# A change to a kernel

A Trainium2 kernel in raw Bass for eight cores. Each change is traced through the code before it is run; then its result is given, and at the end why.

## The inputs

From the reference program:

~~~python
D_MODEL = 1024
BATCH = 4
SEQ = 4096
DEPTH = 1
N_META = 16
CONV_WIDTH = D_MODEL
CONV_KERNEL = 31
POOL_WIDTH = D_MODEL
POOL_WINDOWS = (2, 4, 8, 16)
N_POOL_GROUPS = len(POOL_WINDOWS)
POOL_GROUP_DIM = POOL_WIDTH // N_POOL_GROUPS
N_BRANCHES = 2
D_FF = int(math.ceil(8 * D_MODEL / 3 / 256) * 256)
D_IN = 2 * CONV_WIDTH + POOL_WIDTH + N_BRANCHES * D_MODEL
RMS_EPS = 1e-6
LN_EPS = 1e-5
kernel_name = "hybrid_conv_pool_gated_encoder_block"
def setup_inputs(seed: int = 0) -> dict:
    key = jax.random.key(seed)
    ks = jax.random.split(key, 24)
    f32 = jnp.float32
    L, D = DEPTH, D_MODEL
    def nrm(k, shape, fan_in):
        return jax.random.normal(k, shape, f32) * (fan_in ** -0.5)
    def gain(k, shape):
        return 1.0 + 0.05 * jax.random.normal(k, shape, f32)
    return {
        "x": jax.random.normal(ks[0], (BATCH, SEQ, D), f32),
        "meta_tokens": jax.random.normal(ks[1], (N_META, D), f32),
        "g_mix": gain(ks[2], (L, D)),
        "w_in": nrm(ks[3], (L, D, D_IN), D),
        "b_gate": 0.02 * jax.random.normal(ks[4], (L, N_BRANCHES * D), f32),
        "w_dw": nrm(ks[5], (L, CONV_KERNEL, CONV_WIDTH), CONV_KERNEL),
        "b_dw": 0.02 * jax.random.normal(ks[6], (L, CONV_WIDTH), f32),
        "ln_g": gain(ks[7], (L, CONV_WIDTH)),
        "ln_b": 0.02 * jax.random.normal(ks[8], (L, CONV_WIDTH), f32),
        "w_conv_out": nrm(ks[9], (L, CONV_WIDTH, D), CONV_WIDTH),
        "w_pool": nrm(ks[10], (L, N_POOL_GROUPS, POOL_GROUP_DIM, POOL_GROUP_DIM), POOL_GROUP_DIM),
        "pool_scale": gain(ks[11], (L, POOL_WIDTH)),
        "w_pool_out": nrm(ks[12], (L, POOL_WIDTH, D), POOL_WIDTH),
        "w_o": nrm(ks[13], (L, D, D), D),
        "g_ffn": gain(ks[14], (L, D)),
        "w_ffn_gate": nrm(ks[15], (L, D, D_FF), D),
        "w_ffn_up": nrm(ks[16], (L, D, D_FF), D),
        "w_ffn_down": nrm(ks[17], (L, D_FF, D), D_FF),
        "g_final": gain(ks[18], (D,)),
    }
~~~

## The kernel

This version passes the check below.

~~~python
import numpy as np
import ml_dtypes
import concourse.bass as bass
import concourse.mybir as mybir
from concourse.bass_utils import run_bass_kernel_spmd
F32 = mybir.dt.float32
BF16 = mybir.dt.bfloat16
ALU = mybir.AluOpType
AF = mybir.ActivationFunctionType
D = 1024
KC = 8
SEQ = 4096
BATCH = 4
NMETA = 16
DFF = 2816
NFC = DFF // 128
NCORES = 8
TOK = 2048
TT = 1024
NT = TOK // TT
NB = TT // 512
HALO = 15
EXT = TT + 2 * HALO + 1
REPW = EXT - 3
EXTP = 1056
XROWS = TOK + 2 * HALO + 1
WINS = (2, 4, 8, 16)
RMS_EPS = 1e-6
LN_EPS = 1e-5
GRAN = 64
PSUM_G0 = 10_000_000
RING = 26
UNIT = 1024
PC_BGA, PC_BGB, PC_BDW, PC_LNG, PC_LNB, PC_PSC = 0, 8, 16, 24, 32, 40
PC_COLS = 48
P1_STEPS = ["v0", "v1", "p6", "v2", "c0", "p7", "v3", "c1", "w3", "p4", "v4", "c2", "p5", "v5", "c3", "w2",
            "p2", "v6", "c4", "p3", "v7", "c5", "w1", "p0", "c6", "p1", "c7", "w0"]
P2_STEPS = ["G0", "G1", "P0", "P1", "G2", "P2", "Y0.0", "Y1.0", "Y2.0", "Y0.1", "Y1.1", "Y2.1"]
for _c in range(3, KC):
    P2_STEPS += [f"G{_c}", f"P{_c}", f"Y{_c}.0", f"Y{_c}.1"]
def unit_order():
    names = []
    for st in P1_STEPS:
        c = st[1:]
        if st[0] == "v":
            names += [f"val{c}", f"gate{c}"]
        elif st[0] == "p":
            names.append(f"pool{c}")
        elif st[0] == "c":
            names.append(f"cl{c}")
        elif st[0] == "w":
            names.append(f"wp{c}")
    for st in P2_STEPS:
        c = st[1:].split(".")[0]
        if st[0] == "G":
            names += [f"gA{c}", f"gB{c}"]
        elif st[0] == "P":
            names.append(f"po{c}")
        elif st[0] == "Y" and f"co{c}" not in names:
            names.append(f"co{c}")
    names += [f"wo{k}" for k in range(KC)]
    for f in range(NFC):
        names += [f"fg{f}", f"fu{f}"]
    names += [f"fd{h}_{t}" for h in range(2) for t in range(NFC // 2)]
    return names
UNITS = unit_order()
NU = len(UNITS)
class Prod:
    def __init__(self, sem, inc):
        self.sem = sem
        self.inc = inc
        self.count = 0
class Rec(Prod):
    def __init__(self, name, sem, is_pe=False):
        super().__init__(sem, 1)
        self.name = name
        self.is_pe = is_pe
        self.ops = []
        self.waited = {}
class Sched:
    def __init__(self, nc):
        self.nc = nc
        self.bases = {}
        self.lw = {}
        self.rd = {}
        self.gcache = {}
    def gran(self, ap):
        name = ap.tensor.name
        if name not in self.bases:
            return ()
        key = (name, ap.offset, tuple(ap.ap), str(ap.dtype))
        g = self.gcache.get(key)
        if g is not None:
            return g
        base = self.bases[name]
        esz = mybir.dt.size(ap.dtype)
        dims = [(int(s), int(c)) for (s, c) in list(ap.ap)[1:]]
        if not dims:
            dims = [(1, 1)]
        ls, lc = dims[-1]
        outer = dims[:-1]
        span = ((lc - 1) * abs(ls) + 1) * esz if ls != 0 else esz
        offs = [int(ap.offset) * esz]
        for (s, c) in outer:
            if s == 0 or c == 1:
                continue
            offs = [o + i * s * esz for o in offs for i in range(c)]
        gs = set()
        for o in offs:
            lo = (base + o)
            hi = lo + span
            gs.update(range(lo // GRAN, (hi - 1) // GRAN + 1))
        g = frozenset(gs)
        self.gcache[key] = g
        return g
    def _deps(self, rg, wg, prod, val):
        deps = {}
        def upd(p, v):
            if deps.get(p, 0) < v:
                deps[p] = v
        lw, rd = self.lw, self.rd
        for g in rg:
            w = lw.get(g)
            if w is not None:
                upd(*w)
        for g in wg:
            w = lw.get(g)
            if w is not None:
                upd(*w)
            r = rd.get(g)
            if r:
                for p, v in r.items():
                    upd(p, v)
        for g in rg:
            r = rd.get(g)
            if r is None:
                rd[g] = {prod: val}
            else:
                r[prod] = val
        for g in wg:
            lw[g] = (prod, val)
            rd[g] = None
        return deps
    def _waits(self, rec, deps):
        for p, v in deps.items():
            if p is rec:
                if rec.is_pe:
                    continue
                assert v <= rec.count, "self-dependency on unsignaled op"
            if rec.waited.get(p, 0) >= v:
                continue
            rec.waited[p] = v
            rec.ops.append(("wait", p.sem, v))
    def _sets(self, reads, writes, xr, xw):
        rg = set(xr)
        for a in reads:
            rg.update(self.gran(a))
        wg = set(xw)
        for a in writes:
            wg.update(self.gran(a))
        return rg, wg
    def op(self, rec, fn, reads, writes, signal=True, xr=(), xw=()):
        rg, wg = self._sets(reads, writes, xr, xw)
        deps = self._deps(rg, wg, rec, rec.count + 1)
        self._waits(rec, deps)
        rec.ops.append(("ins", fn, signal))
        if signal:
            rec.count += 1
    def dma(self, rec, dsem, out_ap, in_ap, xr=(), xw=(), val=None):
        rg, wg = self._sets([in_ap], [out_ap], xr, xw)
        if val is None:
            val = dsem.count + 16
        deps = self._deps(rg, wg, dsem, val)
        self._waits(rec, deps)
        rec.ops.append(("dma", out_ap, in_ap, dsem.sem))
        dsem.count += 16
    def wait_prod(self, rec, prod):
        if prod.count > 0 and rec.waited.get(prod, 0) < prod.count:
            rec.waited[prod] = prod.count
            rec.ops.append(("wait", prod.sem, prod.count))
def replay(e, rec):
    for o in rec.ops:
        if o[0] == "wait":
            e.wait_ge(o[1], o[2])
        elif o[0] == "ins":
            r = o[1](e)
            if o[2]:
                r.then_inc(rec.sem, 1)
        else:
            e.dma_start(out=o[1], in_=o[2]).then_inc(o[3], 16)
def build_nc():
    nc = bass.Bass("TRN2", target_bir_lowering=False)
    S = Sched(nc)
    xe = nc.dram_tensor("xe", [XROWS, D], F32, kind="ExternalInput")
    wst = nc.dram_tensor("wst", [NU, 128, UNIT], F32, kind="ExternalInput")
    pc_d = nc.dram_tensor("pc", [128, PC_COLS], F32, kind="ExternalInput")
    gb_d = nc.dram_tensor("gb", [128, 3 * D], F32, kind="ExternalInput")
    id_d = nc.dram_tensor("ident", [128, 128], BF16, kind="ExternalInput")
    ic_d = nc.dram_tensor("invc", [128, 32], F32, kind="ExternalInput")
    out_d = nc.dram_tensor("out", [TOK, D], F32, kind="ExternalOutput")
    base0 = (nc.sbuf_base + 63) // 64 * 64
    top = nc.sbuf_top
    def alloc_at(name, shape, dt, off):
        t = nc.alloc_sbuf_tensor_at(name, list(shape), dt, offset=off)
        S.bases[t.name] = off
        return t
    class Area:
        def __init__(self, start, end):
            self.cur = start
            self.end = end
        def get(self, name, shape, dt):
            size = int(np.prod(shape[1:])) * mybir.dt.size(dt)
            off = self.cur
            self.cur += (size + 63) // 64 * 64
            assert self.cur <= self.end, (name, self.cur, self.end)
            return alloc_at(name, shape, dt, off)
    fix = Area(base0, top)
    ring = [fix.get(f"wr{i}", [128, UNIT], BF16) for i in range(RING)]
    uT = fix.get("uT", [128, KC, EXTP], BF16)
    gb = fix.get("gb_s", [128, 3, D], F32)
    pc = fix.get("pc_s", [128, PC_COLS], F32)
    ident = fix.get("ident_s", [128, 128], BF16)
    ones = fix.get("ones_s", [128, 128], F32)
    nhalf = fix.get("nhalf_s", [128, 16], F32)
    lnst = fix.get("lnst", [128, 32], F32)
    invc = fix.get("invc_s", [128, 32], F32)
    NST = 12
    stats = fix.get("stats", [128, NST, 16], F32)
    tmp8 = fix.get("tmp8", [128, 16], F32)
    R0 = fix.cur
    ff = Area(R0, top)
    h1 = [ff.get(f"h1_{s}", [128, D], F32) for s in range(8)]
    vT = ff.get("vT", [128, KC, TT], BF16)
    f_start = ff.cur
    fT = ff.get("fT", [128, NFC, TT], BF16)
    f_end = ff.cur
    sgf = [ff.get(f"sgf{i}", [128, 512], F32) for i in range(2)]
    s_end = ff.cur
    xt = [ff.get(f"xt{i}", [128, D], F32) for i in range(3)]
    ub = [ff.get(f"ub{i}", [128, D], BF16) for i in range(2)]
    sqj = ff.get("sqj", [128, D], BF16)
    m0 = Area(R0, f_start)
    d_sb = m0.get("d_sb", [128, KC, NB, 512], F32)
    m2T = m0.get("m2T", [128, KC, TT], BF16)
    actT = alloc_at("actT", [128, KC, NB, 1024], BF16, R0)
    m1 = Area(f_start, f_end)
    aT = [m1.get(f"aT{i}", [128, EXTP], BF16) for i in range(3)]
    rep = [m1.get(f"rep{i}", [128, 4, EXTP], BF16) for i in range(2)]
    mT = [m1.get(f"mT{i}", [128, 2, TT], BF16) for i in range(2)]
    s1 = m1.get("s1", [128, EXTP], F32)
    s2 = m1.get("s2", [128, EXTP], F32)
    psb = m1.get("psb", [128, EXTP], F32)
    m1b = Area(f_end, s_end)
    sg = [m1b.get(f"sg{i}", [128, 512], F32) for i in range(2)]
    m1c = Area(s_end, s_end + 12288)
    acc_s = m1c.get("acc_s", [128, NB, 512], F32)
    acc_q = m1c.get("acc_q", [128, NB, 512], F32)
    sq = [m1c.get(f"sq{i}", [128, 512], F32) for i in range(2)]
    m2 = Area(f_start, s_end)
    mergedT = m2.get("mergedT", [128, KC, TT], BF16)
    sgA = [m2.get(f"sgA{i}", [128, 512], F32) for i in range(6)]
    sgB = [m2.get(f"sgB{i}", [128, 512], F32) for i in range(6)]
    tn = [m2.get(f"tn{i}", [128, 512], F32) for i in range(4)]
    psum = []
    for i in range(8):
        t = nc.alloc_psum_tensor(f"ps{i}", [128, 512], F32)
        S.bases[t.name] = PSUM_G0 * GRAN + i * 2048
        psum.append(t)
    psum_bf = [p.bitcast(BF16) for p in psum]
    bank = [0]
    def nb():
        b = bank[0]
        bank[0] = (b + 1) % 8
        return b
    def sem(name):
        return nc.alloc_semaphore(name)
    PE = Rec("pe", sem("s_pe"), is_pe=True)
    ACT = Rec("act", sem("s_act"))
    DVE = Rec("dve", sem("s_dve"))
    POOL = Rec("pool", sem("s_pool"))
    SP = Rec("sp", sem("s_sp"))
    gb_sem = [Prod(sem(f"d_gb{i}"), 16) for i in range(3)]
    cst = [Prod(sem(f"d_cst{i}"), 16) for i in range(3)]
    ring_sem = [Prod(sem(f"d_wr{i}"), 16) for i in range(RING)]
    xt_sem = [Prod(sem(f"d_xt{i}"), 16) for i in range(3)]
    xh_sem = [Prod(sem(f"d_xh{i}"), 16) for i in range(8)]
    out_sem = [Prod(sem(f"d_out{i}"), 16) for i in range(8)]
    rep_sem = [Prod(sem(f"d_rep{i}"), 16) for i in range(2)]
    def pcc(col, c):
        return pc[:, col + c:col + c + 1]
    seq = [n for _ in range(NT) for n in range(NU)]
    wstate = {"next": 0, "li": 0, "freed": 0}
    def unit_cols(n):
        return 512 if UNITS[n].startswith("wp") else UNIT
    def load_next():
        li = wstate["next"]
        n = seq[li]
        w = unit_cols(n)
        S.dma(POOL, ring_sem[li % RING], ring[li % RING][:, 0:w], wst.ap()[n][:, 0:w])
        wstate["next"] = li + 1
    def prefetch(limit=None):
        end = min(len(seq), wstate["freed"] + RING)
        if limit is not None:
            end = min(end, wstate["next"] + limit)
        while wstate["next"] < end:
            load_next()
    def take(name):
        li = wstate["li"]
        assert UNITS[seq[li]] == name, (UNITS[seq[li]], name)
        assert li < wstate["next"], name
        wstate["li"] = li + 1
        return ring[li % RING]
    def rel(k=1):
        wstate["freed"] += k
        prefetch()
    stat_i = [0]
    def stat_slot():
        i = stat_i[0]
        stat_i[0] = (i + 1) % NST
        return stats[:, i, :]
    def mm(out, lhsT, rhs, start, stop, signal):
        S.op(PE, lambda e: e.matmul(out, lhsT=lhsT, rhs=rhs, start=start, stop=stop),
             [lhsT, rhs], [out], signal=signal)
    def mm8(bk, w, rhs_of, n, cc=0):
        for k in range(KC):
            mm(psum[bk][:, 0:n], w[:, k * 128:(k + 1) * 128], rhs_of(k), k == 0, k == KC - 1, k == KC - 1)
    def rms_rstd(src, n):
        st = stat_slot()
        ms, rs, me = st[0:n, 0:1], st[0:n, 1:2], st[0:n, 2:3]
        S.op(ACT, lambda e: e.activation(out=sqj[0:n, :], in_=src, func=AF.Square, scale=1.0 / 32.0, accum_out=ms),
             [src], [sqj[0:n, :], ms])
        S.op(DVE, lambda e: e.tensor_scalar(out=me, in0=ms, scalar1=RMS_EPS, scalar2=None, op0=ALU.add), [ms], [me])
        S.op(POOL, lambda e: e.tensor_tensor(out=rs, in0=me, in1=nhalf[0:n, 0:1], op=ALU.pow), [me, nhalf[0:n, 0:1]], [rs])
        return rs
    def norm_chain(src, n, gidx, q):
        norm_scale(src, n, gidx, q, rms_rstd(src, n))
    def norm_scale(src, n, gidx, q, rs):
        u = ub[q][0:n, :]
        g_ap = gb[0:n, gidx, :]
        S.op(DVE, lambda e: e.scalar_tensor_tensor(out=u, in0=src, scalar=rs, in1=g_ap, op0=ALU.mult, op1=ALU.mult),
             [src, rs, g_ap], [u])
    def norm_transpose(n, dstT, col0, q, eng=None):
        b = nb()
        pb = psum_bf[b]
        idn = ident[0:n, 0:n]
        for k in range(KC):
            o = pb[:, k * 128:k * 128 + n]
            i_ = ub[q][0:n, k * 128:(k + 1) * 128]
            S.op(PE, lambda e, o=o, i_=i_: e.transpose(out=o, in_=i_, identity=idn), [i_, idn], [o],
                 signal=(k == KC - 1))
        src3 = pb[:].rearrange("p (k c) -> p k c", k=KC)[:, :, 0:n]
        dst3 = dstT[:, :, col0:col0 + n]
        if eng is DVE:
            S.op(DVE, lambda e: e.tensor_copy(out=dst3, in_=src3), [src3], [dst3])
        else:
            S.op(ACT, lambda e: e.activation(out=dst3, in_=src3, func=AF.Copy), [src3], [dst3])
    SUBS = [(r, min(128, EXT - r)) for r in range(0, EXT, 128)]
    xbuf = {}
    def s0_load(i, idx):
        r, n = SUBS[idx]
        row0 = i * TT + r
        if i == 0 and idx < 8:
            buf, sm = h1[idx], xh_sem[idx]
        else:
            buf, sm = xt[idx % 3], xt_sem[idx % 3]
        xbuf[(i, idx)] = buf
        S.dma(SP, sm, buf[0:n, :], xe.ap()[row0:row0 + n, :])
    def s0_chain(i, idx):
        r, n = SUBS[idx]
        norm_chain(xbuf[(i, idx)][0:n, :], n, 0, idx % 2)
    def s0_transpose(i, idx, eng=None):
        r, n = SUBS[idx]
        norm_transpose(n, uT, r, idx % 2, eng)
    COLS = [(0, 352), (352, 352), (704, 351)]
    vg_w = {}
    i_tile = [0]
    def vg_block(c, bi):
        if bi == 0:
            vg_w[c] = (take(f"val{c}"), take(f"gate{c}"))
        wv, wg = vg_w[c]
        c0, n = COLS[bi]
        bv, bg = nb(), nb()
        mm8(bg, wg, lambda k: uT[:, k, c0:c0 + n], n)
        mm8(bv, wv, lambda k: uT[:, k, c0:c0 + n], n)
        sgo = sg[bi % 2][:, 0:n]
        pgi, pvi = psum[bg][:, 0:n], psum[bv][:, 0:n]
        ao = aT[c % 3][:, c0:c0 + n]
        S.op(ACT, lambda e: e.activation(out=sgo, in_=pgi, func=AF.Tanh, scale=0.5), [pgi], [sgo])
        S.op(DVE, lambda e: e.scalar_tensor_tensor(out=ao, in0=sgo, scalar=1.0, in1=pvi, op0=ALU.add, op1=ALU.mult),
             [pvi, sgo], [ao])
    def im2col(c):
        st = c % 2
        tot = rep_sem[st].count + 16 * 16
        for s_ in range(4):
            for j in range(4):
                o = rep[st][32 * s_:32 * s_ + 32, j, 0:REPW]
                i_ = aT[c % 3][32 * j:32 * j + 32, s_:s_ + REPW]
                S.dma(SP, rep_sem[st], o, i_, val=tot)
    def vg_done(c):
        rel(2)
        if c < 2 and (i_tile[0], c) != (0, 0):
            im2col(c)
    def conv(c):
        st = c % 2
        bia = pcc(PC_BDW, c)
        cl = take(f"cl{c}")
        for b in range(NB):
            bc = nb()
            for q in range(8):
                for j in range(4):
                    o = psum[bc][32 * j:32 * j + 32, :]
                    lt = cl[:, (j * 8 + q) * 32:(j * 8 + q + 1) * 32]
                    r_ = rep[st][:, j, b * 512 + 4 * q:b * 512 + 4 * q + 512]
                    S.op(PE, lambda e, o=o, lt=lt, r_=r_, q=q, j=j: e.matmul(
                        o, lhsT=lt, rhs=r_, start=(q == 0), stop=(q == 7), tile_position=(0, 32 * j)),
                        [lt, r_], [o], signal=(q == 7 and j == 3))
            dso, pci = d_sb[:, c, b, :], psum[bc][:]
            S.op(ACT, lambda e, dso=dso, pci=pci: e.activation(out=dso, in_=pci, func=AF.Identity, bias=bia, scale=0.5),
                 [pci, bia], [dso])
            sqo = acc_q[:, b, :] if c == 0 else sq[b][:]
            S.op(ACT, lambda e, dso=dso, sqo=sqo: e.activation(out=sqo, in_=dso, func=AF.Square), [dso], [sqo])
            if c > 0:
                a_s, a_q = acc_s[:, b, :], acc_q[:, b, :]
                p_s = d_sb[:, 0, b, :] if c == 1 else a_s
                S.op(DVE, lambda e, a_s=a_s, p_s=p_s, dso=dso: e.tensor_tensor(out=a_s, in0=p_s, in1=dso, op=ALU.add),
                     [p_s, dso], [a_s])
                S.op(DVE, lambda e, a_q=a_q, sqo=sqo: e.tensor_tensor(out=a_q, in0=a_q, in1=sqo, op=ALU.add),
                     [a_q, sqo], [a_q])
        rel(1)
        if c + 2 < KC:
            im2col(c + 2)
    def poolcols(i, c):
        wp = take(f"pool{c}")
        for (c0, n) in COLS:
            bp = nb()
            mm8(bp, wp, lambda k: uT[:, k, c0:c0 + n], n)
            po, pi_ = psb[:, c0:c0 + n], psum[bp][:, 0:n]
            S.op(ACT, lambda e, po=po, pi_=pi_: e.activation(out=po, in_=pi_, func=AF.Copy), [pi_], [po])
        rel(1)
        g = c // 2
        w = WINS[g]
        srcb, width = psb, EXT
        step, tgl = 1, 0
        while step < w:
            dstb = (s1, s2)[tgl]
            nw = width - step
            a0, a1, do = srcb[:, 0:nw], srcb[:, step:step + nw], dstb[:, 0:nw]
            S.op(DVE, lambda e, do=do, a0=a0, a1=a1: e.tensor_tensor(out=do, in0=a0, in1=a1, op=ALU.add), [a0, a1], [do])
            srcb, width = dstb, nw
            step *= 2
            tgl ^= 1
        off = HALO - w // 2
        Sw, pm = srcb[:, off:off + TT], psb[:, HALO:HALO + TT]
        mt = mT[g % 2]
        mo = mt[:, c % 2, :]
        S.op(DVE, lambda e: e.scalar_tensor_tensor(out=mo, in0=Sw, scalar=1.0 / w, in1=pm, op0=ALU.mult, op1=ALU.subtract),
             [Sw, pm], [mo])
        if i == NT - 1:
            Sw8 = srcb[:, off + TT - 8:off + TT]
            ic8 = invc[:, g * 8:(g + 1) * 8]
            p8 = psb[:, HALO + TT - 8:HALO + TT]
            t8 = tmp8[:, 0:8]
            mo8 = mt[:, c % 2, TT - 8:TT]
            S.op(DVE, lambda e: e.tensor_tensor(out=t8, in0=Sw8, in1=ic8, op=ALU.mult), [Sw8, ic8], [t8])
            S.op(DVE, lambda e: e.tensor_tensor(out=mo8, in0=t8, in1=p8, op=ALU.subtract), [t8, p8], [mo8])
    def wpool(g):
        wpl = take(f"wp{g}")
        mt = mT[g % 2]
        for b in range(NB):
            for jo in range(2):
                c = 2 * g + jo
                bw = nb()
                for k in range(2):
                    mm(psum[bw][:], wpl[:, k * 256 + jo * 128:k * 256 + jo * 128 + 128], mt[:, k, b * 512:(b + 1) * 512],
                       k == 0, k == 1, k == 1)
                m2o, pwi, sc = m2T[:, c, b * 512:(b + 1) * 512], psum[bw][:], pcc(PC_PSC, c)
                S.op(ACT, lambda e, m2o=m2o, pwi=pwi, sc=sc: e.activation(out=m2o, in_=pwi, func=AF.Identity, scale=sc),
                     [pwi, sc], [m2o])
        rel(1)
    def ln_sums(b):
        bk = nb()
        for w, acc in ((0, acc_s), (1, acc_q)):
            for j in range(4):
                o = psum[bk][:, w * 4 + j:w * 4 + j + 1]
                mm(o, acc[:, b, j * 128:j * 128 + 128], ones[:, 0:1], True, True, w == 1 and j == 3)
        mean4, msq4, rstd4 = (lnst[:, b * 16 + 4 * k:b * 16 + 4 * k + 4] for k in range(3))
        ps4, pq4 = psum[bk][:, 0:4], psum[bk][:, 4:8]
        S.op(DVE, lambda e: e.tensor_scalar(out=mean4, in0=ps4, scalar1=1.0 / D, scalar2=None, op0=ALU.mult), [ps4], [mean4])
        S.op(DVE, lambda e: e.tensor_tensor(out=msq4, in0=mean4, in1=mean4, op=ALU.mult), [mean4], [msq4])
        S.op(DVE, lambda e: e.scalar_tensor_tensor(out=msq4, in0=pq4, scalar=1.0 / D, in1=msq4, op0=ALU.mult, op1=ALU.subtract),
             [pq4, msq4], [msq4])
        S.op(DVE, lambda e: e.tensor_scalar(out=msq4, in0=msq4, scalar1=LN_EPS, scalar2=None, op0=ALU.add), [msq4], [msq4])
        S.op(POOL, lambda e: e.tensor_tensor(out=rstd4, in0=msq4, in1=nhalf[:, 0:4], op=ALU.pow), [msq4, nhalf[:]], [rstd4])
    def ln_spread(b, w):
        src = lnst[:, b * 16 + 8 * w:b * 16 + 8 * w + 4]
        dg = tn[w * 2 + b][:]
        o3 = dg.rearrange("p (j t) -> p j t", j=4)
        i0 = ident[:].unsqueeze(1).to_broadcast([128, 4, 128])
        i1 = src.unsqueeze(2).to_broadcast([128, 4, 128])
        S.op(DVE, lambda e: e.tensor_tensor(out=o3, in0=i0, in1=i1, op=ALU.mult), [ident[:], src], [dg])
    def ln_bcast(b, w):
        bm = nb()
        dg = tn[w * 2 + b][:]
        mm(psum[bm][:], ones[:], dg, True, True, True)
        dst, pmi = (acc_s, acc_q)[w][:, b, :], psum[bm][:]
        S.op(ACT, lambda e: e.activation(out=dst, in_=pmi, func=AF.Copy), [pmi], [dst])
    ti = [0]
    lnq = []
    def ln_chunk(c, b):
        mean, rstd = acc_s[:, b, :], acc_q[:, b, :]
        t = tn[ti[0] % 4][:]
        ti[0] += 1
        dso, ao = d_sb[:, c, b, :], actT[:, c, b, 0:512]
        lg, lb = pcc(PC_LNG, c), pcc(PC_LNB, c)
        S.op(DVE, lambda e: e.tensor_tensor(out=t, in0=dso, in1=mean, op=ALU.subtract), [dso, mean], [t])
        S.op(DVE, lambda e: e.tensor_tensor(out=t, in0=t, in1=rstd, op=ALU.mult), [t, rstd], [t])
        S.op(ACT, lambda e: e.activation(out=ao, in_=t, func=AF.Silu, bias=lb, scale=lg), [t, lg, lb], [ao])
    def ln_step():
        if lnq:
            c, b = lnq.pop(0)
            ln_chunk(c, b)
    def gates(c):
        wa, wb = take(f"gA{c}"), take(f"gB{c}")
        g = 0
        for b in range(NB):
            c0 = HALO + b * 512
            for w, dst, col in ((wa, sgA, PC_BGA), (wb, sgB, PC_BGB)):
                bk = nb()
                mm8(bk, w, lambda k: uT[:, k, c0:c0 + 512], 512)
                o, p_, bia = dst[(c % 3) * 2 + b][:], psum[bk][:], pcc(col, c)
                S.op(ACT, lambda e, o=o, p_=p_, bia=bia: e.activation(out=o, in_=p_, func=AF.Tanh, bias=bia, scale=0.5),
                     [p_, bia], [o])
                if c == 0 and g in (1, 2):
                    ln_sums(g - 1)
                if c == 1 and g == 0:
                    ln_spread(0, 0)
                    ln_spread(0, 1)
                    ln_bcast(0, 0)
                    ln_spread(1, 0)
                    ln_spread(1, 1)
                if c == 1 and g == 1:
                    ln_bcast(0, 1)
                    lnq.extend((k, 0) for k in range(KC))
                if c == 1 and g == 2:
                    ln_bcast(1, 0)
                if c == 1 and g == 3:
                    ln_bcast(1, 1)
                    lnq.extend((k, 1) for k in range(KC))
                ln_step()
                g += 1
        rel(2)
    def pool_out(c):
        w = take(f"po{c}")
        for b in range(NB):
            bk = nb()
            mm8(bk, w, lambda k: m2T[:, k, b * 512:(b + 1) * 512], 512)
            t, p_ = sgB[(c % 3) * 2 + b][:], psum[bk][:]
            S.op(DVE, lambda e, t=t, p_=p_: e.scalar_tensor_tensor(out=t, in0=t, scalar=1.0, in1=p_, op0=ALU.add, op1=ALU.mult),
                 [p_, t], [t])
            ln_step()
        rel(1)
    co_w = {}
    def conv_out(c, b):
        if b == 0:
            co_w[c] = take(f"co{c}")
        w = co_w[c]
        bk = nb()
        mm8(bk, w, lambda k: actT[:, k, b, 0:512], 512)
        ta, tb, p_ = sgA[(c % 3) * 2 + b][:], sgB[(c % 3) * 2 + b][:], psum[bk][:]
        mo = mergedT[:, c, b * 512:(b + 1) * 512]
        S.op(DVE, lambda e: e.scalar_tensor_tensor(out=ta, in0=ta, scalar=1.0, in1=p_, op0=ALU.add, op1=ALU.mult), [ta, p_], [ta])
        S.op(DVE, lambda e: e.tensor_tensor(out=mo, in0=ta, in1=tb, op=ALU.add), [ta, tb], [mo])
        ln_step()
    def xres_load(i, s):
        r0 = i * TT + HALO + s * 128
        S.dma(SP, xt_sem[s % 3], xt[s % 3][:], xe.ap()[r0:r0 + 128, :])
    def wo_tile(i, s, wos):
        for h in range(2):
            bo = nb()
            for k in range(KC):
                mm(psum[bo][:], mergedT[:, k, s * 128:(s + 1) * 128], wos[k][:, h * 512:(h + 1) * 512],
                   k == 0, k == KC - 1, k == KC - 1 or (h == 1 and s == 7))
            ho, xi, poi = h1[s][:, h * 512:(h + 1) * 512], xt[s % 3][:, h * 512:(h + 1) * 512], psum[bo][:]
            S.op(DVE, lambda e, ho=ho, xi=xi, poi=poi: e.scalar_tensor_tensor(out=ho, in0=poi, scalar=0.5, in1=xi,
                                                                              op0=ALU.mult, op1=ALU.add), [poi, xi], [ho])
        if s + 3 < 8:
            xres_load(i, s + 3)
    ff_w = {}
    fi = [0]
    def ffn(f, b):
        if b == 0:
            ff_w[f] = (take(f"fg{f}"), take(f"fu{f}"))
        wg, wu = ff_w[f]
        bg, bu = nb(), nb()
        mm8(bg, wg, lambda k: vT[:, k, b * 512:(b + 1) * 512], 512)
        mm8(bu, wu, lambda k: vT[:, k, b * 512:(b + 1) * 512], 512)
        so, pgi, pui = sgf[fi[0] % 2][:], psum[bg][:], psum[bu][:]
        fi[0] += 1
        fo = fT[:, f, b * 512:(b + 1) * 512]
        S.op(ACT, lambda e: e.activation(out=so, in_=pgi, func=AF.Silu), [pgi], [so])
        S.op(DVE, lambda e: e.tensor_tensor(out=fo, in0=pui, in1=so, op=ALU.mult), [pui, so], [fo])
        if b == NB - 1:
            rel(2)
    def down(i, h):
        wd = []
        for s in range(8):
            bd = nb()
            for jf in range(NFC):
                t, j = jf // 2, jf % 2
                if s == 0 and j == 0:
                    wd.append(take(f"fd{h}_{t}"))
                last_use = s == 7 and j == 1
                mm(psum[bd][:], fT[:, jf, s * 128:(s + 1) * 128], wd[t][:, j * 512:(j + 1) * 512],
                   jf == 0, jf == NFC - 1, jf == NFC - 1 or last_use)
                if last_use and h == 0:
                    rel(1)
            ho, pdi = h1[s][:, h * 512:(h + 1) * 512], psum[bd][:]
            S.op(DVE, lambda e, ho=ho, pdi=pdi: e.tensor_tensor(out=ho, in0=pdi, in1=ho, op=ALU.add), [pdi, ho], [ho])
            if h == 1:
                hs = h1[s][:]
                rs = rms_rstd(hs, 128)
                gf = gb[:, 2, :]
                S.op(DVE, lambda e, hs=hs, rs=rs: e.scalar_tensor_tensor(out=hs, in0=hs, scalar=rs, in1=gf,
                                                                         op0=ALU.mult, op1=ALU.mult), [hs, rs, gf], [hs])
                r0 = i * TT + s * 128
                S.dma(ACT, out_sem[s], out_d.ap()[r0:r0 + 128, :], hs)
        if h == 1:
            rel(NFC // 2)
    def run_p1(i, steps):
        for st in steps:
            k = int(st[1:])
            if st[0] == "v":
                for bi in range(3):
                    vg_block(k, bi)
                vg_done(k)
            elif st[0] == "p":
                poolcols(i, k)
            elif st[0] == "c":
                conv(k)
            else:
                wpool(k)
    s0_load(0, 0)
    S.dma(SP, cst[0], ident[:], id_d.ap())
    S.dma(SP, gb_sem[0], gb[:, 0, :], gb_d.ap()[:, 0:D])
    s0_load(0, 1)
    s0_load(0, 2)
    S.op(POOL, lambda e: e.memset(nhalf[:], -0.5), [], [nhalf[:]])
    S.op(POOL, lambda e: e.memset(ones[:], 1.0), [], [ones[:]])
    warm_i, warm_o = nhalf[:, 0:1], stats[:, 0, 3:4]
    S.op(ACT, lambda e: e.activation(out=warm_o, in_=warm_i, func=AF.Silu), [warm_i], [warm_o])
    s0_chain(0, 0)
    prefetch(2)
    s0_chain(0, 1)
    s0_load(0, 3)
    s0_load(0, 4)
    s0_load(0, 5)
    after = {2: ((0, 0),), 5: ((1, 0), (0, 1)), 8: ((0, 2), (1, 1), (1, 2))}
    for idx in range(9):
        s0_transpose(0, idx, DVE if idx % 2 else ACT)
        if idx + 2 < 9:
            s0_chain(0, idx + 2)
        if idx == 1:
            prefetch(2)
        if idx == 5:
            prefetch(4)
        if idx == 1:
            s0_load(0, 6)
            s0_load(0, 7)
            s0_load(0, 8)
            S.dma(SP, cst[1], pc[:], pc_d.ap())
        for c, bi in after.get(idx, ()):
            vg_block(c, bi)
            if (c, bi) == (0, 2):
                im2col(0)
    prefetch()
    for i in range(NT):
        i_tile[0] = i
        if i == 0:
            vg_done(0)
            vg_done(1)
        else:
            run_p1(i, P1_STEPS[:2])
        run_p1(i, P1_STEPS[2:])
        if i == 0:
            S.dma(SP, cst[2], invc[:], ic_d.ap())
            S.dma(SP, gb_sem[1], gb[:, 1, :], gb_d.ap()[:, D:2 * D])
            S.dma(SP, gb_sem[2], gb[:, 2, :], gb_d.ap()[:, 2 * D:3 * D])
        if i == 0:
            hb = pc[:, PC_BGA:PC_BGA + 16]
            S.op(DVE, lambda e: e.tensor_scalar(out=hb, in0=hb, scalar1=0.5, scalar2=None, op0=ALU.mult), [hb], [hb])
        for st in P2_STEPS:
            c = int(st[1])
            if st[0] == "G":
                gates(c)
            elif st[0] == "P":
                pool_out(c)
            else:
                conv_out(c, int(st[3]))
                if st[3] == "1":
                    rel(1)
            if st == "Y2.1":
                for s in range(3):
                    xres_load(i, s)
        assert not lnq
        wos = [take(f"wo{k}") for k in range(KC)]
        prs = None
        for s in range(8):
            wo_tile(i, s, wos)
            if s >= 1:
                norm_scale(h1[s - 1][:], 128, 1, (s - 1) % 2, prs)
            prs = rms_rstd(h1[s][:], 128)
            if s >= 2:
                norm_transpose(128, vT, (s - 2) * 128, s % 2)
        norm_scale(h1[7][:], 128, 1, 1, prs)
        rel(8)
        ffn(0, 0)
        ffn(1, 0)
        norm_transpose(128, vT, 6 * 128, 0)
        ffn(2, 0)
        norm_transpose(128, vT, 7 * 128, 1)
        ffn(0, 1)
        ffn(1, 1)
        ffn(2, 1)
        nxt = i + 1 < NT
        if nxt:
            s0_load(i + 1, 0)
            s0_load(i + 1, 1)
            s0_load(i + 1, 2)
            s0_chain(i + 1, 0)
        for f in range(3, NFC):
            ffn(f, 0)
            ffn(f, 1)
            idx = (f - 3) // 2
            if nxt and f % 2 == 0 and idx < 9:
                if idx + 1 < 9:
                    s0_chain(i + 1, idx + 1)
                s0_transpose(i + 1, idx)
                if idx + 3 < 9:
                    s0_load(i + 1, idx + 3)
        down(i, 0)
        down(i, 1)
    for q in range(8):
        S.wait_prod(ACT, out_sem[q])
    with nc.Block() as block:
        @block.tensor
        def _(e):
            replay(e, PE)
        @block.scalar
        def _(e):
            replay(e, ACT)
        @block.vector
        def _(e):
            replay(e, DVE)
        @block.gpsimd
        def _(e):
            replay(e, POOL)
        @block.sync
        def _(e):
            replay(e, SP)
    return nc
def _weight_units(inputs):
    f32 = np.float32
    def sl(w, c0):
        return np.asarray(w, f32)[0][:, c0:c0 + 128].reshape(KC, 128, 128).transpose(1, 0, 2).reshape(128, UNIT)
    where = {"val": ("w_in", 0), "gate": ("w_in", D), "pool": ("w_in", 2 * D), "gA": ("w_in", 3 * D), "gB": ("w_in", 4 * D),
             "po": ("w_pool_out", 0), "co": ("w_conv_out", 0), "fg": ("w_ffn_gate", 0), "fu": ("w_ffn_up", 0)}
    wst = np.zeros((NU, 128, UNIT), f32)
    wdw = np.asarray(inputs["w_dw"], f32)[0]
    wpad = np.concatenate([wdw, np.zeros((1, D), f32)], 0).reshape(8, 4, KC, 4, 32)
    for n, name in enumerate(UNITS):
        key = name.rstrip("0123456789")
        if name.startswith("fd"):
            h, t = (int(v) for v in name[2:].split("_"))
            rows = np.asarray(inputs["w_ffn_down"], f32)[0][256 * t:256 * t + 256, 512 * h:512 * h + 512]
            wst[n] = rows.reshape(2, 128, 512).transpose(1, 0, 2).reshape(128, UNIT)
            continue
        idx = int(name[len(key):])
        if key == "cl":
            blk = wpad[:, :, idx]
            for s_ in range(4):
                for ch in range(32):
                    wst[n].reshape(128, 4, 8, 32)[32 * s_ + ch, :, :, ch] = blk[:, s_, :, ch].T
        elif key == "wp":
            wst[n, :, 0:512] = np.asarray(inputs["w_pool"], f32)[0][idx].reshape(2, 128, 256).transpose(1, 0, 2).reshape(128, 512)
        elif key == "wo":
            wst[n] = np.asarray(inputs["w_o"], f32)[0][128 * idx:128 * idx + 128]
        else:
            w, c0 = where[key]
            wst[n] = sl(inputs[w], c0 + 128 * idx)
    return wst
def _host_inputs(inputs):
    f32 = np.float32
    x = np.asarray(inputs["x"], f32)
    meta = np.asarray(inputs["meta_tokens"], f32)
    def fm(v):
        return np.ascontiguousarray(np.asarray(v, f32).reshape(KC, 128).T)
    pc = np.zeros((128, PC_COLS), f32)
    bg = np.asarray(inputs["b_gate"], f32)[0]
    pc[:, PC_BGA:PC_BGA + 8] = fm(bg[:D])
    pc[:, PC_BGB:PC_BGB + 8] = fm(bg[D:])
    pc[:, PC_BDW:PC_BDW + 8] = fm(inputs["b_dw"][0])
    pc[:, PC_LNG:PC_LNG + 8] = fm(inputs["ln_g"][0])
    pc[:, PC_LNB:PC_LNB + 8] = fm(inputs["ln_b"][0])
    pc[:, PC_PSC:PC_PSC + 8] = fm(inputs["pool_scale"][0])
    gb = np.stack([np.asarray(inputs["g_mix"], f32)[0], np.asarray(inputs["g_ffn"], f32)[0],
                   np.asarray(inputs["g_final"], f32)], 0).reshape(1, 3 * D)
    gb = np.ascontiguousarray(np.broadcast_to(gb, (128, 3 * D)))
    ident = np.eye(128, dtype=ml_dtypes.bfloat16)
    T = SEQ + NMETA
    shared = {"wst": _weight_units(inputs), "pc": pc, "gb": gb, "ident": ident,}
    maps = []
    for core in range(NCORES):
        b, half = core // 2, core % 2
        xe = np.zeros((XROWS, D), f32)
        if half == 0:
            xe[0:HALO] = meta[NMETA - HALO:NMETA]
            xe[HALO:] = x[b, 0:TOK + HALO + 1]
        else:
            xe[0:HALO + TOK] = x[b, TOK - HALO:SEQ]
        invc = np.zeros((128, 32), f32)
        for g, w in enumerate(WINS):
            left = w // 2
            right = w - 1 - left
            for jj in range(8):
                if half == 0:
                    cnt = w
                else:
                    t = T - 8 + jj
                    cnt = min(t + right + 1, T) - max(t - left, 0)
                invc[:, g * 8 + jj] = 1.0 / cnt
        m = dict(shared)
        m["xe"] = xe
        m["invc"] = invc
        maps.append(m)
    return maps
_NC_CACHE = {}
def kernel(**inputs):
    maps = _host_inputs(inputs)
    if "nc" not in _NC_CACHE:
        _NC_CACHE["nc"] = build_nc()
    nc = _NC_CACHE["nc"]
    res = run_bass_kernel_spmd(nc, maps, core_ids=list(range(NCORES)))
    out = np.empty((BATCH, SEQ, D), np.float32)
    for core in range(NCORES):
        b, half = core // 2, core % 2
        out[b, half * TOK:(half + 1) * TOK] = res.results[core]["out"]
    return out
~~~

## The check

Each version is built for the chip and then run in the instruction-level simulator with its race detector on. The run must end, and the outputs must be finite and agree with the reference within bounds. A version can fail by a data race, a semaphore race, a deadlock, NaN or inf, wrong values, a read of memory that it has not written, or a refusal by the build. The simulator fills memory that was never written with NaN and refuses most reads of bytes that still belong to an earlier tile. The race detector takes semaphore waits and drains, with what follows from them, as order. Queue order serves between TensorE's matmuls and transposes, except in the row-tile case below; on another engine it does not order a compute instruction's write after an earlier compute instruction's read, whatever the distance. It also counts as data races, when nothing orders them, two engines on one PSUM bank and 32-partition quadrant, reads included; two matmuls from different row tiles of one tiling mode into one bank and quadrant; and two Pool instructions in which different Q7 cores both read or both write the same 16 partitions, the cores being counted from each operand's start partition. A wait on an engine's compute instruction covers its earlier compute instructions. Most reads of SBUF or PSUM bytes last written under another tensor's name are refused, padding included.

## Change 1, to the kernel above

~~~diff
--- before.py
+++ after.py
@@ -100,7 +100,10 @@
         ls, lc = dims[-1]
         outer = dims[:-1]
         span = ((lc - 1) * abs(ls) + 1) * esz if ls != 0 else esz
-        offs = [int(ap.offset) * esz]
+        pitch, parts = int(ap.ap[0][0]), int(ap.ap[0][1])
+        p0, free = (int(ap.offset) // pitch, int(ap.offset) % pitch) if pitch > 0 else (0, int(ap.offset))
+        groups = range(p0 // 32, (p0 + parts - 1) // 32 + 1)
+        offs = [free * esz]
         for (s, c) in outer:
             if s == 0 or c == 1:
                 continue
@@ -109,7 +112,7 @@
         for o in offs:
             lo = (base + o)
             hi = lo + span
-            gs.update(range(lo // GRAN, (hi - 1) // GRAN + 1))
+            gs.update(4 * t + q for t in range(lo // GRAN, (hi - 1) // GRAN + 1) for q in groups)
         g = frozenset(gs)
         self.gcache[key] = g
         return g
@@ -222,12 +225,14 @@
     ident = fix.get("ident_s", [128, 128], BF16)
     ones = fix.get("ones_s", [128, 128], F32)
     nhalf = fix.get("nhalf_s", [128, 16], F32)
+    hsum = fix.get("hsum", [128, 8, 16], F32)
     lnst = fix.get("lnst", [128, 32], F32)
     invc = fix.get("invc_s", [128, 32], F32)
     NST = 12
     stats = fix.get("stats", [128, NST, 16], F32)
     tmp8 = fix.get("tmp8", [128, 16], F32)
     R0 = fix.cur
+    NUB = 4
     ff = Area(R0, top)
     h1 = [ff.get(f"h1_{s}", [128, D], F32) for s in range(8)]
     vT = ff.get("vT", [128, KC, TT], BF16)
@@ -237,7 +242,7 @@
     sgf = [ff.get(f"sgf{i}", [128, 512], F32) for i in range(2)]
     s_end = ff.cur
     xt = [ff.get(f"xt{i}", [128, D], F32) for i in range(3)]
-    ub = [ff.get(f"ub{i}", [128, D], BF16) for i in range(2)]
+    ub = [ff.get(f"ub{i}", [128, D], BF16) for i in range(NUB)]
     sqj = ff.get("sqj", [128, D], BF16)
     m0 = Area(R0, f_start)
     d_sb = m0.get("d_sb", [128, KC, NB, 512], F32)
@@ -284,8 +289,9 @@
     ring_sem = [Prod(sem(f"d_wr{i}"), 16) for i in range(RING)]
     xt_sem = [Prod(sem(f"d_xt{i}"), 16) for i in range(3)]
     xh_sem = [Prod(sem(f"d_xh{i}"), 16) for i in range(8)]
-    out_sem = [Prod(sem(f"d_out{i}"), 16) for i in range(8)]
-    rep_sem = [Prod(sem(f"d_rep{i}"), 16) for i in range(2)]
+    out_sem = [Prod(sem(f"d_out{i}"), 16) for i in range(9)]
+    rep_sem = [[Prod(sem(f"d_rep{i}_{k}"), 16) for i in range(2)] for k in range(2)]
+    xp_sem = [Prod(sem(f"d_xp{i}"), 16) for i in range(9)]
     def pcc(col, c):
         return pc[:, col + c:col + c + 1]
     seq = [n for _ in range(NT) for n in range(NU)]
@@ -356,24 +362,25 @@
             S.op(ACT, lambda e: e.activation(out=dst3, in_=src3, func=AF.Copy), [src3], [dst3])
     SUBS = [(r, min(128, EXT - r)) for r in range(0, EXT, 128)]
     xbuf = {}
-    def s0_load(i, idx):
+    def s0_load(i, idx, eng=None):
         r, n = SUBS[idx]
         row0 = i * TT + r
         if i == 0 and idx < 8:
             buf, sm = h1[idx], xh_sem[idx]
         else:
             buf, sm = xt[idx % 3], xt_sem[idx % 3]
+        if eng is POOL:
+            sm = xp_sem[idx]
         xbuf[(i, idx)] = buf
-        S.dma(SP, sm, buf[0:n, :], xe.ap()[row0:row0 + n, :])
+        S.dma(eng or SP, sm, buf[0:n, :], xe.ap()[row0:row0 + n, :])
     def s0_chain(i, idx):
         r, n = SUBS[idx]
-        norm_chain(xbuf[(i, idx)][0:n, :], n, 0, idx % 2)
+        norm_chain(xbuf[(i, idx)][0:n, :], n, 0, idx % NUB)
     def s0_transpose(i, idx, eng=None):
         r, n = SUBS[idx]
-        norm_transpose(n, uT, r, idx % 2, eng)
+        norm_transpose(n, uT, r, idx % NUB, eng)
     COLS = [(0, 352), (352, 352), (704, 351)]
     vg_w = {}
-    i_tile = [0]
     def vg_block(c, bi):
         if bi == 0:
             vg_w[c] = (take(f"val{c}"), take(f"gate{c}"))
@@ -390,15 +397,15 @@
              [pvi, sgo], [ao])
     def im2col(c):
         st = c % 2
-        tot = rep_sem[st].count + 16 * 16
+        tots = [rep_sem[k][st].count + 8 * 16 for k in range(2)]
         for s_ in range(4):
             for j in range(4):
                 o = rep[st][32 * s_:32 * s_ + 32, j, 0:REPW]
                 i_ = aT[c % 3][32 * j:32 * j + 32, s_:s_ + REPW]
-                S.dma(SP, rep_sem[st], o, i_, val=tot)
+                S.dma((POOL, SP)[s_ % 2], rep_sem[s_ % 2][st], o, i_, val=tots[s_ % 2])
     def vg_done(c):
         rel(2)
-        if c < 2 and (i_tile[0], c) != (0, 0):
+        if c < 2:
             im2col(c)
     def conv(c):
         st = c % 2
@@ -519,6 +526,15 @@
         if lnq:
             c, b = lnq.pop(0)
             ln_chunk(c, b)
+    ln_plan = {
+        (0, 0): (lambda: ln_sums(0),),
+        (0, 1): (lambda: ln_sums(1),),
+        (0, 2): (lambda: ln_spread(0, 0), lambda: ln_spread(0, 1)),
+        (0, 3): (lambda: ln_bcast(0, 0), lambda: ln_spread(1, 0), lambda: ln_spread(1, 1)),
+        (1, 0): (lambda: ln_bcast(0, 1), lambda: lnq.extend((k, 0) for k in range(KC))),
+        (1, 1): (lambda: ln_bcast(1, 0),),
+        (1, 2): (lambda: ln_bcast(1, 1), lambda: lnq.extend((k, 1) for k in range(KC))),
+    }
     def gates(c):
         wa, wb = take(f"gA{c}"), take(f"gB{c}")
         g = 0
@@ -530,22 +546,8 @@
                 o, p_, bia = dst[(c % 3) * 2 + b][:], psum[bk][:], pcc(col, c)
                 S.op(ACT, lambda e, o=o, p_=p_, bia=bia: e.activation(out=o, in_=p_, func=AF.Tanh, bias=bia, scale=0.5),
                      [p_, bia], [o])
-                if c == 0 and g in (1, 2):
-                    ln_sums(g - 1)
-                if c == 1 and g == 0:
-                    ln_spread(0, 0)
-                    ln_spread(0, 1)
-                    ln_bcast(0, 0)
-                    ln_spread(1, 0)
-                    ln_spread(1, 1)
-                if c == 1 and g == 1:
-                    ln_bcast(0, 1)
-                    lnq.extend((k, 0) for k in range(KC))
-                if c == 1 and g == 2:
-                    ln_bcast(1, 0)
-                if c == 1 and g == 3:
-                    ln_bcast(1, 1)
-                    lnq.extend((k, 1) for k in range(KC))
+                for fn in ln_plan.get((c, g), ()):
+                    fn()
                 ln_step()
                 g += 1
         rel(2)
@@ -616,14 +618,25 @@
                     rel(1)
             ho, pdi = h1[s][:, h * 512:(h + 1) * 512], psum[bd][:]
             S.op(DVE, lambda e, ho=ho, pdi=pdi: e.tensor_tensor(out=ho, in0=pdi, in1=ho, op=ALU.add), [pdi, ho], [ho])
+            sh = hsum[:, s, h:h + 1]
+            S.op(ACT, lambda e, ho=ho, sh=sh: e.activation(out=sqj[:, 0:512], in_=ho, func=AF.Square, scale=1.0 / 32.0,
+                                                           accum_out=sh), [ho], [sqj[:, 0:512], sh])
             if h == 1:
-                hs = h1[s][:]
-                rs = rms_rstd(hs, 128)
-                gf = gb[:, 2, :]
-                S.op(DVE, lambda e, hs=hs, rs=rs: e.scalar_tensor_tensor(out=hs, in0=hs, scalar=rs, in1=gf,
-                                                                         op0=ALU.mult, op1=ALU.mult), [hs, rs, gf], [hs])
+                st = stat_slot()
+                me, rs = st[:, 0:1], st[:, 1:2]
+                s0_, s1_ = hsum[:, s, 0:1], hsum[:, s, 1:2]
+                S.op(DVE, lambda e, me=me, s0_=s0_, s1_=s1_: e.scalar_tensor_tensor(
+                    out=me, in0=s0_, scalar=RMS_EPS, in1=s1_, op0=ALU.add, op1=ALU.add), [s0_, s1_], [me])
+                S.op(POOL, lambda e, me=me, rs=rs: e.tensor_tensor(out=rs, in0=me, in1=nhalf[:, 0:1], op=ALU.pow),
+                     [me, nhalf[:, 0:1]], [rs])
                 r0 = i * TT + s * 128
-                S.dma(ACT, out_sem[s], out_d.ap()[r0:r0 + 128, :], hs)
+                parts = 2 if (s == 7 and i == NT - 1) else 1
+                w_ = D // parts
+                for p_ in range(parts):
+                    hs, gf = h1[s][:, p_ * w_:(p_ + 1) * w_], gb[:, 2, p_ * w_:(p_ + 1) * w_]
+                    S.op(DVE, lambda e, hs=hs, rs=rs, gf=gf: e.scalar_tensor_tensor(out=hs, in0=hs, scalar=rs, in1=gf,
+                                                                                    op0=ALU.mult, op1=ALU.mult), [hs, rs, gf], [hs])
+                    S.dma((ACT, SP)[p_], (out_sem[s], out_sem[8])[p_], out_d.ap()[r0:r0 + 128, p_ * w_:(p_ + 1) * w_], hs)
         if h == 1:
             rel(NFC // 2)
     def run_p1(i, steps):
@@ -648,36 +661,34 @@
     S.op(POOL, lambda e: e.memset(ones[:], 1.0), [], [ones[:]])
     warm_i, warm_o = nhalf[:, 0:1], stats[:, 0, 3:4]
     S.op(ACT, lambda e: e.activation(out=warm_o, in_=warm_i, func=AF.Silu), [warm_i], [warm_o])
+    prefetch(2)
     s0_chain(0, 0)
+    s0_chain(0, 1)
+    s0_load(0, 3, POOL)
+    s0_load(0, 4, POOL)
+    s0_load(0, 5, POOL)
+    S.dma(SP, cst[1], pc[:], pc_d.ap())
+    s0_chain(0, 2)
     prefetch(2)
-    s0_chain(0, 1)
-    s0_load(0, 3)
-    s0_load(0, 4)
-    s0_load(0, 5)
+    s0_load(0, 6, POOL)
+    s0_load(0, 7, POOL)
+    s0_load(0, 8, POOL)
     after = {2: ((0, 0),), 5: ((1, 0), (0, 1)), 8: ((0, 2), (1, 1), (1, 2))}
     for idx in range(9):
         s0_transpose(0, idx, DVE if idx % 2 else ACT)
-        if idx + 2 < 9:
-            s0_chain(0, idx + 2)
-        if idx == 1:
-            prefetch(2)
-        if idx == 5:
-            prefetch(4)
-        if idx == 1:
-            s0_load(0, 6)
-            s0_load(0, 7)
-            s0_load(0, 8)
-            S.dma(SP, cst[1], pc[:], pc_d.ap())
+        if idx + 3 < 9:
+            s0_chain(0, idx + 3)
+        if idx >= 4:
+            prefetch(1)
         for c, bi in after.get(idx, ()):
             vg_block(c, bi)
             if (c, bi) == (0, 2):
                 im2col(0)
-    prefetch()
     for i in range(NT):
-        i_tile[0] = i
         if i == 0:
-            vg_done(0)
-            vg_done(1)
+            rel(2)
+            im2col(1)
+            rel(2)
         else:
             run_p1(i, P1_STEPS[:2])
         run_p1(i, P1_STEPS[2:])
@@ -707,17 +718,17 @@
         for s in range(8):
             wo_tile(i, s, wos)
             if s >= 1:
-                norm_scale(h1[s - 1][:], 128, 1, (s - 1) % 2, prs)
+                norm_scale(h1[s - 1][:], 128, 1, (s - 1) % NUB, prs)
             prs = rms_rstd(h1[s][:], 128)
             if s >= 2:
-                norm_transpose(128, vT, (s - 2) * 128, s % 2)
-        norm_scale(h1[7][:], 128, 1, 1, prs)
+                norm_transpose(128, vT, (s - 2) * 128, (s - 2) % NUB)
+        norm_scale(h1[7][:], 128, 1, 7 % NUB, prs)
         rel(8)
         ffn(0, 0)
         ffn(1, 0)
-        norm_transpose(128, vT, 6 * 128, 0)
+        norm_transpose(128, vT, 6 * 128, 6 % NUB)
         ffn(2, 0)
-        norm_transpose(128, vT, 7 * 128, 1)
+        norm_transpose(128, vT, 7 * 128, 7 % NUB)
         ffn(0, 1)
         ffn(1, 1)
         ffn(2, 1)
@@ -739,7 +750,7 @@
                     s0_load(i + 1, idx + 3)
         down(i, 0)
         down(i, 1)
-    for q in range(8):
+    for q in range(9):
         S.wait_prod(ACT, out_sem[q])
     with nc.Block() as block:
         @block.tensor
~~~

### Trace

1. Hunks in order.
 - `gran`: a granule now carries a 32-partition group, `4 * t + q`.
 - New `hsum` [128,8,16] F32; `NUB = 4` gives four `ub` slots.
 - `out_sem` grows to 9; `rep_sem` is now [queue][slot]; new `xp_sem` (9).
 - `s0_load` may issue on POOL; `i_tile` is gone; `im2col` splits its DMAs over POOL and SP.
 - `ln_plan` moves the layer-norm steps one gate group or more earlier.
 - `down` sums squares per half into `hsum`; the last store is split over ACT and SP.
 - The start-up order, prefetches, `ub` indices and final waits are changed.

2. `gran`. Flat offsets are partition * row + element. For `rep[st][32*s_:32*s_+32, j, 0:REPW]` the row is 4*1056 = 4224, so the offset is 32*s_*4224 + j*1056. That gives p0 = 32*s_, free = j*1056, and one group, s_. For `aT[c % 3][32*j:...]` the row is 1056: group j, free s_. A full operand has p0 = 0, parts = 128, groups 0..3; n = 31 gives group 0. With q in 0..3, `4*t+q` is unique. PSUM starts at granule 10,000,000, clear of SBUF. The mapping is exact, so overlapping accesses still share a granule.

3. Does a PSUM bank lose its cross-column protection? Each evacuation reads from column 0, and each reuse first writes a range that contains column 0. In `conv` the first write per quadrant is the full 512 columns. A transpose begins at k = 0, granule 0. So the first PE write meets the earlier reader in each of its quadrants, and later PE writes follow on the queue.

4. `im2col`, st = 0, first call: both `tots` are 0 + 128. s_ = 0,2 go to POOL and `rep_sem[0][0]`; s_ = 1,3 go to SP and `rep_sem[1][0]`; eight DMAs of 16 each. Could a DMA wait on its own batch total? The destinations differ in group s_, or in j at 2112 bytes apart (33 granules, 2104 written), so no shared granule exists. The first conv matmul reads `rep[st][:, j, ...]`, groups 0..3, and so waits for both semaphores at 128.

5. Second use of the slot, `im2col(2)`: the rd entries name PE's conv(0) signals and lw names the old 128; both queues wait for them. PE had already waited for both totals, so increments towards 256 cannot begin before 128 is reached. A later DVE wait for an `aT` slot at 128 is met only by the first batch's increments. `aT` reads record both producers in every group, since each s_ reads all j; `vg_block(3,*)` therefore waits for both queues.

6. Can POOL block in a cycle? It now holds ring loads, `pow`, x loads and half the im2col copies. Each wait names work emitted earlier, and the batch totals are completed before anything else is emitted. PE counts `count + 1` are signalled at the end of the same matmul group, before its consumer is emitted. Every queue follows one emission order, so no cycle forms.

7. Start-up loads. `s0_load(0,3..7,POOL)` write h1[3..7], and idx 8 writes xt[2] with `xp_sem[8]`. All are emitted before the loop that chains idx 3..8. These are F32 to F32 copies, which need no special engine. `pc` still arrives through `cst[1]` before any bias use. Chain idx+3 writes ub[(idx+3)%4], last transposed at idx-1: at idx 1, chain 4 writes ub[0], read by transpose 0. The first `sq` writes over xt[2], in `conv(1)`, find `xp_sem[8]` and the readers in lw and rd.

8. Ring. 2+2 loads, then five of one at idx 4..8, give 9. val1 and gate1 (li 2,3) are taken at idx 5, when at least 6 are loaded. `rel(2)` allows up to 28: li 26,27 reuse slots 0,1, whose last readers, `vg_block(0,2)`, were emitted at idx 8. The second `rel(2)` reaches 30, slots 2,3, after `vg_block(1,2)`. For i = 1 `vg_done` issues both im2cols. No use of `i_tile` remains.

9. `ln_plan`. tn use: spread(0,0) tn[0], (0,1) tn[2], (1,0) tn[1], (1,1) tn[3]. Does a chunk overwrite a diagonal before its broadcast? bcast(0,0) is emitted at (0,3). bcast(0,1) at (1,0) precedes chunk 1, which writes tn[0]. bcast(1,0) at (1,1) precedes chunk 2, tn[1]. bcast(1,1) at (1,2) precedes chunk 3, tn[2], and tn[3] falls at (1,3). Each source is consumed first. acc_s and acc_q are overwritten only after both `ln_sums` calls.

10. Chunk counting: G1 emits 1-4, P0 and P1 5-8, G2 9-12, P2 13-14, Y0.0 and Y1.0 15-16. Y0.0 needs b = 0 chunks 1-8; Y0.1 needs 9-16 and comes after Y2.0. The xres loads that overwrite acc_s come at Y2.1, with lnq empty. Sixteen chunks leave ti%4 at 0 for the next tile. tn[0] overlaps `psb`, whose granules carry the waits.

11. `down`. Each half is squared after its DVE add: `accum_out=sh`, scale 1/32, so two sums divided by 1024. `me = s0 + RMS_EPS + s1` equals mean square plus eps; pow -0.5 follows. Both hsum columns are written before being read, h = 0 in `down(i,0)`. The final multiply overwrites h1 only after ACT's reads, by rd. The pow has all operands in SBUF at partition 0.

12. Last store: i = 1, s = 7 sends columns 0:512 on ACT with `out_sem[7]` and 512:1024 on SP with `out_sem[8]`. Disjoint bytes; `range(9)` waits for both.

13. `wo` loop: scale (s-1)%4, transpose (s-2)%4; the tail uses ub[2] and ub[3]. They match. i = 1's chain 0 writes ub[0], read last by transpose 4.

14. Space: fixed part 85,056, h1 and vT 49,152, fT and sgf 49,152, xt 12,288, ub 8,192, sqj 2,048; sum 205,888. The Trainium skill's SBUF page puts about 208 KiB (212,992) as usable, leaving 7,104 before the unseen base. `m1c` still covers xt only. Semaphores come to about 70, against the 256 on the core, of which some are reserved.

15. Weighing. No fault was found. The riskiest new access is conv's read of a `rep` slot filled by two queues; the read of all four groups, with `val=tots[s_ % 2]`, makes PE wait for both totals. A pass is expected; what doubt remains lies in the AP row step that `gran` assumes and the exact SBUF base.

Verdict before the run: it passes the check (chance of passing: 88 in 100).

### Result

The version passed the check. It also gave the right result on a Trainium2 chip.

## Why change 1 passed

A near version failed with a data race:

~~~text
RaceCondition: Single-core race (core 0)
WRITE(rep0_106) without proper synchronization with prior op READ(rep0_106) which is PE instruction #241, but this WRITE is only synchronized with PE instructions through #240. The current op is SDMA packets on HWDGE queue of SP (qSPDynamicHW) engines 0,1,2,3,4,5,6,7,8,9,10,11,12,13,14,15 (#22 on engine 0).
Prior Instruction I-409 :  PE Matmult out=[dt.float32@ps6_set:[[512, 32], [1, 512]]] in=[dt.bfloat16@rep0_106_set:[[4224, 128], [1, 512]], dt.bfloat16@wr7_50_set:[[1024, 128], [1, 32]]] start_tensor_calc=True stop_tensor_calc=False tile_size=(128, 32) tile_position=(0, 0) 
[cut]
~~~

From that version to this one:

~~~diff
--- before.py
+++ after.py
@@ -101,5 +101,8 @@
         outer = dims[:-1]
         span = ((lc - 1) * abs(ls) + 1) * esz if ls != 0 else esz
-        offs = [int(ap.offset) * esz]
+        pitch, parts = int(ap.ap[0][0]), int(ap.ap[0][1])
+        p0, free = (int(ap.offset) // pitch, int(ap.offset) % pitch) if pitch > 0 else (0, int(ap.offset))
+        groups = range(p0 // 32, (p0 + parts - 1) // 32 + 1)
+        offs = [free * esz]
         for (s, c) in outer:
             if s == 0 or c == 1:
@@ -110,5 +113,5 @@
             lo = (base + o)
             hi = lo + span
-            gs.update(range(lo // GRAN, (hi - 1) // GRAN + 1))
+            gs.update(4 * t + q for t in range(lo // GRAN, (hi - 1) // GRAN + 1) for q in groups)
         g = frozenset(gs)
         self.gcache[key] = g
@@ -409,6 +412,4 @@
         bia = pcc(PC_BDW, c)
         cl = take(f"cl{c}")
-        for k in range(2):
-            S.wait_prod(PE, rep_sem[k][st])
         for b in range(NB):
             bc = nb()
~~~

The easiest place to break was the reuse of a `rep` slot by two queues. The deciding rule comes from the code: `_deps` orders only accesses that share a granule. The old `offs = [int(ap.offset) * esz]` counts the partition in the flat offset. A destination at `32 * s_` with s_ = 1 therefore lands 32 * 4224 * 2 = 270336 bytes above the slot's base, on granules that the conv read never records.

In the near version s_ = 0 on POOL met the recorded read, while s_ = 1 and 3 on SP did not. The message shows this: an SP write to rep0 against a PE read through wr7 into ps6, at `tile_position=(0, 0)` with start set. Counting units and banks gives cl0 = slot 7 and bank 6, so the read is the first matmul of `conv(0)`. The write is likely an s_ = 1 copy of `im2col(2)`, ordered only through #240. The removed `S.wait_prod(PE, rep_sem[k][st])` made PE wait for the copies, not the copies for PE.

Now `offs = [free * esz]` and `for q in groups` put s_ in group s_, so SP waits for conv's signal, and PE for both totals. In the kernel before the change all 16 copies followed s_ = 0's wait on the SP queue and shared one semaphore total.

The trace in hindsight. The forecast was right. Steps 2 and 5 decided it: step 2 shows that the new mapping is exact, and step 5 that both queues wait for conv(0) before refilling the slot. The near run confirms that this wait matters. Step 15 names the other direction, the conv read, as riskiest; the reported pair was the SP write after the read. False in step 3: "Each evacuation reads from column 0"; `pq4` reads `psum[bk][:, 4:8]`, from column 4. It lies in the same 64-byte granule, so the conclusion stands. The sums 205,888 and 7,104 and the 70 semaphores recount. The build settles the doubt about the SBUF base, and the race-free run the one about the row step.

To carry over. When copies into one buffer are split over two queues, check that the dependency tracker sees every partition slice, and that each queue itself waits for the earlier reads, not only that the reader waits for both queues.
